# A change to a kernel

A Trainium2 kernel in Tile. Each change is traced through the code before it is run; then its result is given, and at the end why.

## The inputs

From the reference program:

~~~python
D_MODEL = 1024
BATCH = 1
SEQ = 512
DEPTH = 2
DEC_BATCH = 8
DEC_SEQ = 16
PAST_LEN = 256
CHUNK = 64
N_PREV_CHUNKS = 8
WINDOW = N_PREV_CHUNKS * CHUNK
BAND = (N_PREV_CHUNKS + 1) * CHUNK
N_HEADS = 8
HEAD_DIM = 64
ATTN_W = N_HEADS * HEAD_DIM
CONV_W = 512
CONV_K = 3
REL_CLIP = 128
N_REL = 2 * REL_CLIP + 1
D_FF = 2816
EPS = 1e-6
NEG_INF = -1e30
IN_COLS = 3 * CONV_W + 3 * ATTN_W + 2 * D_MODEL
kernel_name = "hybrid_shortconv_chunkband_macaron_step"
_drawn_inputs = setup_inputs
def setup_inputs(seed: int = 0) -> dict:
    key = jax.random.key(seed)
    ks = jax.random.split(key, 24)
    f32 = jnp.float32
    kv_rows = min(WINDOW, PAST_LEN)
    def nrm(k, shape, scale):
        return jax.random.normal(k, shape, f32) * scale
    def gain(k, shape):
        return 1.0 + 0.02 * jax.random.normal(k, shape, f32)
    return {
        "x_prompt": nrm(ks[0], (BATCH, SEQ, D_MODEL), 1.0),
        "x_sample": nrm(ks[1], (DEC_BATCH, DEC_SEQ, D_MODEL), 1.0),
        "cache_k": nrm(ks[2], (DEPTH, DEC_BATCH, kv_rows, N_HEADS, HEAD_DIM), 1.0),
        "cache_v": nrm(ks[3], (DEPTH, DEC_BATCH, kv_rows, N_HEADS, HEAD_DIM), 1.0),
        "state_conv": nrm(ks[4], (DEPTH, DEC_BATCH, CONV_K - 1, CONV_W), 1.0),
        "norm_ffn1": gain(ks[5], (DEPTH, D_MODEL)),
        "w_ffn1_gu": nrm(ks[6], (DEPTH, D_MODEL, 2 * D_FF), D_MODEL ** -0.5),
        "w_ffn1_down": nrm(ks[7], (DEPTH, D_FF, D_MODEL), D_FF ** -0.5),
        "norm_mix": gain(ks[8], (DEPTH, D_MODEL)),
        "w_in": nrm(ks[9], (DEPTH, D_MODEL, IN_COLS), D_MODEL ** -0.5),
        "b_gate": nrm(ks[10], (DEPTH, 2 * D_MODEL), 0.02),
        "w_conv": nrm(ks[11], (DEPTH, CONV_K, CONV_W), CONV_K ** -0.5),
        "rel_bias": nrm(ks[12], (DEPTH, N_HEADS, N_REL), 0.1),
        "w_conv_out": nrm(ks[13], (DEPTH, CONV_W, D_MODEL), CONV_W ** -0.5),
        "w_attn_out": nrm(ks[14], (DEPTH, ATTN_W, D_MODEL), ATTN_W ** -0.5),
        "w_o": nrm(ks[15], (DEPTH, D_MODEL, D_MODEL), D_MODEL ** -0.5),
        "norm_ffn2": gain(ks[16], (DEPTH, D_MODEL)),
        "w_ffn2_gu": nrm(ks[17], (DEPTH, D_MODEL, 2 * D_FF), D_MODEL ** -0.5),
        "w_ffn2_down": nrm(ks[18], (DEPTH, D_FF, D_MODEL), D_FF ** -0.5),
        "norm_final": gain(ks[19], (D_MODEL,)),
    }
def setup_inputs(seed=0):
    import zlib
    import numpy as np
    out = dict(_drawn_inputs(seed))
    spreads = {}
    factors = {'norm_ffn1': 3.304,
     'b_gate': 29.241,
     'rel_bias': 20.466,
     'norm_ffn2': 5.412,
     'norm_final': 8.049}
    for name, (base, spread) in spreads.items():
        noise = np.random.default_rng([zlib.crc32(name.encode()), seed]).standard_normal(out[name].shape)
        drawn = base * np.exp(spread * noise) if base else spread * noise
        out[name] = __import__('jax').numpy.asarray(drawn.astype(out[name].dtype))
    for name, factor in factors.items():
        out[name] = (out[name] * factor).astype(out[name].dtype)
    return out
~~~

## The kernel

This version passes the check below. Parts that the changes do not touch are left out, as marked.

~~~python
from contextlib import ExitStack
import numpy as np
import concourse.bass as bass
import concourse.tile as tile
from concourse import mybir
from concourse._compat import with_exitstack
from concourse.masks import make_identity
F32 = mybir.dt.float32
F32R = mybir.dt.float32r
AF = mybir.ActivationFunctionType
ALU = mybir.AluOpType
PSUM = bass.MemoryType.PSUM
P = 128
D = 1024
L = 2
SEQ = 512
NB = 8
TS = 16
T = SEQ + NB * TS
HT = T // 2
# ... lines 21 to 23 left out
AW = H * HD
CW = 512
FF = 2816
KT = D // P
FT = FF // P
FH = FT // 2
CT = CW // P
CHUNK = 64
CLIP = 128
CH = 1024
EPS = 1e-6
NEG = -1e30
USEG = 2 + TS
NP = KT // 2
NT = T // P
# ... lines 39 to 45 stand in the diff
O_BG = O_GF + KT
O_WC = O_BG + L * 2 * KT
O_ST = O_WC + L * 3 * CT
NSM = O_ST + L * CT * NB * 2
def chunk_at(name, j):
    at = 0
    for n in FFNS[name][0]:
        if j < at + n:
            return at, n
        at += n
def by_seven(name, j):
    at, n = chunk_at(name, j)
    return n == 4 and at >= FFNS[name][1] and at + n < FT
def ffn_order(name):
    chunks, plain = FFNS[name]
    out, held, j0 = [], [], 0
    for n in chunks:
        ms = list(range(KT)) if held else []
        step = max(2, -(-KT // n))
# ... lines 65 to 72 stand in the diff
        held = list(range(j0, j0 + n))
        j0 += n
    return out + [("cut", None)] + [("down", [(m, held)]) for m in range(KT)]
def mixer_order():
    mix = lambda *rows: ("mix", rows)
    out = [("v", None)] + [mix(("q", p), ("k", p)) for p in range(AW // P)]
    for c in range(0, CT, 2):
        out += [mix(("C", c + i), ("V", c + i)) for i in range(2)] + [mix(("B", c), ("B", c + 1))]
    gates = [mix(("g", m), ("g", m + 1)) for m in range(0, 2 * KT, 2)]
    out += gates[:2] + [("co", m) for m in range(4)]
    for i, g in enumerate(gates[2:]):
# ... lines 84 to 86 left out
def kinds():
    out = []
    def plain(n):
        out.extend([8] * (n // 8) + [n % 8] * (n % 8 > 0))
    def ffn(name):
        held = 0
        for what, a in ffn_order(name):
            if what == "gu":
                plain(held)
                held = 0
                out.append("gu")
            elif what == "std":
                held += 2 * KT
            elif what == "cut":
                plain(held)
                held = 0
            elif what == "rows":
                plain(held)
                held = 0
                out.append("gu")
            else:
                held += sum(len(js) for _, js in a)
        plain(held)
    for l in range(L):
        ffn(f"a{l}")
        held = 0
        for what, _ in mixer_order():
            if what == "mix":
                plain(held)
                held = 0
                out.append("mix")
            else:
                held += {"v": KT * AW // P, "o": KT}.get(what, CT)
        plain(held)
        ffn(f"b{l}")
# ... lines 122 to 124 left out
def halves(t):
    return t.rearrange("p (a b) -> p a b", a=2)
@with_exitstack
def trunk(ctx: ExitStack, tc: tile.TileContext, xin, wst, small, pbias, samplebias, kcache, vcache,
          yout, ko, vo, co):
    nc = tc.nc
    PE, DVE, ACT, POOL, SP = nc.tensor, nc.vector, nc.scalar, nc.gpsimd, nc.sync
    cp = ctx.enter_context(tc.tile_pool(name="cp", bufs=1))
    xp = ctx.enter_context(tc.tile_pool(name="xp", bufs=1))
    hp = ctx.enter_context(tc.tile_pool(name="hp", bufs=KT))
    wp = ctx.enter_context(tc.tile_pool(name="wp", bufs=3))
    tp = ctx.enter_context(tc.tile_pool(name="tp", bufs=4))
    sp = ctx.enter_context(tc.tile_pool(name="sp", bufs=2))
    ps = ExitStack()
    banks = {}
    def layout(name, pairs):
        ps.close()
        banks.clear()
        for tag, n in (("acc", 2 * pairs), ("pr", 4 - 4 * pairs), ("att", 4)):
# ... lines 144 to 146 left out
    ORDERED = {mybir.EngineType.PE, mybir.EngineType.DVE, mybir.EngineType.Activation}
    def acc(name):
        return banks["acc"].tile([P, 2, 512], F32, tag="acc", name=name)
# ... lines 150 to 157 left out
        DVE.tensor_tensor(out=lo, in0=src, in1=hi.bitcast(F32), op=ALU.subtract)
# ... lines 159 to 172 left out
            raw = wp.tile([P, CH], F32, tag="raw", name=f"raw{n}", bufs=3)
# ... lines 174 to 177 left out
        DVE.tensor_tensor(out=out, in0=a, in1=b, op=ALU.add)
# ... lines 179 to 181 left out
    def source(i):
        if i >= len(slabs):
            return None
        if i not in sources:
# ... lines 186 to 191 left out
            else:
# ... lines 193 to 198 left out
                elif arg == 1:
                    flush()
# ... lines 201 to 205 left out
                elif arg == 2:
                    if kind == "gu":
# ... lines 208 to 214 left out
    def prep(i):
# ... lines 216 to 219 left out
        hi = wp.tile([P, CH], F32R, tag="whi", name=f"whi{i}", bufs=3)
        lo = wp.tile([P, CH], F32R, tag="wlo", name=f"wlo{i}", bufs=3)
        ready.append((hi, lo))
        o = 0
        for src, c in parts:
            d = slice(o, o + c.stop - c.start)
            o = d.stop
            ACT.copy(hi[:, d], src[:, c])
            pending.append((lo[:, d], src[:, c], hi[:, d]))
    def flush():
        for lo, src, hi in pending:
            DVE.tensor_tensor(out=lo, in0=src, in1=hi.bitcast(F32), op=ALU.subtract)
        pending.clear()
    used = [0]
    def slab(hold=False):
        flush()
        i = used[0]
        used[0] += 1
        while len(ready) < min(i + 2, len(slabs)):
            prep(len(ready))
            flush()
        prep(i + 2)
        if not hold:
            flush()
        return ready[i], slabs[i]
    def ahead():
        source(len(ready))
    def begin():
        prep(used[0] + 2)
# ... lines 249 to 254 left out
    class Tiles:
        def __init__(self):
            self.cur = None
            self.at = self.n = 0
        def take(self):
            if self.at == self.n:
                self.cur, (kind, _, width) = slab(hold[0])
                assert kind == "plain"
                self.at, self.n = 0, width // P
            j = self.at
            self.at += 1
            return tuple(c[:, j * P : (j + 1) * P] for c in self.cur)
# ... lines 267 to 282 stand in the diff
            pass
    def block(ps, s, half, ops, ks, start, stop):
        for kp in ks:
            w = [z[:, (half * NP + kp) * P : (half * NP + kp + 1) * P] for z in s]
            xh, xl = ops(kp)
            for j, (a, b) in enumerate(((w[0], xh), (w[0], xl), (w[1], xh))):
                PE.matmul(ps, a, b, start=start and kp == 0 and j == 0,
                          stop=stop and kp == NP - 1 and j == 2, skip_group_check=True)
    sm = cp.tile([P, NSM], F32, name="sm")
# ... lines 292 to 299 left out
    less = cp.tile([P, L * KT], F32, name="less")
    POOL.tensor_scalar(out=less, in0=sm[:, O_GM : O_GM + L * KT], scalar1=-1.0, scalar2=None, op0=ALU.mult)
# ... lines 302 to 305 left out
            raws.append(wp.tile([P, CH], F32, tag="raw", name="raw0", bufs=3))
# ... lines 307 to 309 left out
    def norm(name, goff, ssum):
        out = []
        for k in range(KT):
# ... lines 313 to 315 left out
            ACT.activation(hi, x[k], AF.Copy, scale=g)
            DVE.scalar_tensor_tensor(out=lo, in0=x[k], scalar=g, in1=hi.bitcast(F32),
                                     op0=ALU.mult, op1=ALU.subtract)
# ... lines 319 to 333 left out
        def spread():
            for a in range(2):
                c = slice(a * HT, (a + 1) * HT)
                ps = pr(f"nbc{name}_{a}")[:, :HT]
                PE.matmul(ps, ones, ssum[:, c], start=True, stop=True)
                ACT.copy(st.rr[:, c], ps)
        return out, st, (sums, spread)
    class Stats:
# ... lines 342 to 345 left out
        def sums(self, parts, ps):
            self.ps = ps
            for c in range(NT):
                for i, z in enumerate(parts):
                    PE.matmul(ps[:, c : c + 1], z[:, c * P : (c + 1) * P], ones[:, 0:1],
                              start=i == 0, stop=i == len(parts) - 1)
        def roots(self):
            ACT.activation(self.s, self.ps[:, :NT], AF.Sqrt, bias=epst[:, 0:1], scale=1.0 / D)
# ... lines 354 to 360 left out
        DVE.tensor_tensor(out=halves(out), in0=two(ps), in1=halves(rr), op=ALU.mult)
    class Expand(Stats):
# ... lines 363 to 370 left out
        def final(self, m, square=True):
# ... lines 372 to 378 left out
            else:
                O = self.fp.tile([P, 5, HT], F32, name=f"xo{n}", tag="odd", bufs=1)
            E = self.E
# ... lines 382 to 386 left out
            B = O[:, 3:5] if odd else E[:, 0:3:2]
# ... lines 388 to 418 left out
        def flush(self):
            for lo, src, hi in self.late:
                DVE.tensor_tensor(out=lo, in0=src, in1=hi.bitcast(F32), op=ALU.subtract)
            self.late.clear()
        def weights(self, m):
# ... lines 424 to 460 left out
    def opening(fp, name, goff, n, put, tails):
        ACT.copy(early, epst)
        ex = Expand(fp, name, goff, None)
        h = []
        whi, wlo = (wp.tile([P, CH], F32R, tag=f"w{t}", name=f"w{t}0", bufs=3) for t in ("hi", "lo"))
# ... lines 466 to 482 left out
        us, gs, ps = [], [], []
# ... lines 484 to 504 left out
        at = {2: {4: begun}, 3: {1: lambda: ex.spread([att(f"nbc{name}_{a}")[:, :HT] for a in range(2)])}}
        for i in range(2 * n):
# ... lines 507 to 510 left out
            if i == 0:
                for k in range(KT):
# ... lines 513 to 516 left out
                    if k == 4:
                        flush()
# ... lines 519 to 525 left out
            flush()
# ... lines 527 to 532 left out
        ahead()
        begin()
        out(2 * n - 1)
        def parts(j, u):
# ... lines 537 to 539 left out
            put(j, (hi, lo))
        for j in sorted(range(n), key=lambda j: j < 2):
            tails.append(lambda j=j: parts(j, us[j]))
        ex.rest = None
        return ex
    def seven(n, bank, X, c1, u2, c5, first, second, third, last):
        def new(i):
            return bank(f"m{i}{n}")[:, :HT]
        def mul(ps, s, half, x, start):
            for ks in (range(NP // 2), range(NP // 2, NP)):
                block(ps, s, half, x, ks, start, True)
                yield
        def weights():
            with tc.high_priority(offset=150):
                return chunk()
        s, pa = weights(), new("a")
        yield from mul(pa, s, 0, X["11"], True)
        with soon():
            ACT.copy(c1, pa)
        pb = new("b")
        yield from mul(pb, s, 1, X["21"], True)
        with soon():
            first(pb)
        s = weights()
        yield from mul(pa, s, 0, X["N6"], False)
        with soon():
            ACT.copy(u2, pa)
        pc = new("c")
        yield from mul(pc, s, 1, X["T5"], True)
        with soon():
            ACT.copy(c5, pc)
        s = weights()
        yield from mul(pa, s, 0, X["T7"], False)
        with soon():
            second(pa)
        yield from mul(pc, s, 1, X["22"], False)
        with soon():
            third(pc)
        s = weights()
# ... lines 579 to 585 stand in the diff
        def mul(ps, s, half, x, ks, start, stop):
# ... lines 587 to 593 stand in the diff
        c1, u2 = (z[:, i] for i, z in enumerate([cap("c1_")] * 2))
        c5 = cap("c5_")[:, 0]
        rho = ex.rho
        if first:
            new = not ex.known
            s0, s1 = quiet(), quiet()
            mul(pa, s0, 0, X11, every, True, True)
            ACT.copy(c1, pa)
            if ex.rest:
                ex.rest()
            flush()
# ... lines 605 to 607 left out
            for t in tails[:2]:
                t()
            mul(pc, s1, 1, XT5, every, True, True)
            ACT.copy(c5, pc)
            if new:
                mul(pb, s0, 1, X21, most, True, True)
                mul(pa, s1, 0, XN6, most, False, True)
                mul(pb, s0, 1, X21, end, True, True)
                mul(pa, s1, 0, XN6, end, False, True)
            else:
                mul(pa, s1, 0, XN6, every, False, True)
                mul(pb, s0, 1, X21, every, True, True)
            ACT.copy(u2, pa)
            add(u[:, t1], pb, c1)
            for t in tails[2:]:
                t()
            tails.clear()
            s2 = quiet()
            prep(len(ready))
            flush()
            def third():
                mul(pc, s2, 1, X22, every, False, True)
                add(u[:, t2], pc, u2)
            if new:
                third()
                ex.total(acc(f"nps{n}")[:, 0])
# ... lines 634 to 636 left out
            mul(pa, s2, 0, XT7, every, False, True)
            add(g[:, t2], pa, c5)
            flush()
            if new:
                nbc = acc(f"nbc{n}")
                ex.spread([nbc[:, a, :HT] for a in range(2)])
            DVE.tensor_tensor(out=g[:, t2], in0=g[:, t2], in1=rho[:, t2], op=ALU.mult)
            if not new:
                third()
                prep(len(ready))
                flush()
            s3 = slab(True)[0]
        else:
            s0 = quiet()
            mul(pa, s0, 0, X11, every, True, True)
            ACT.copy(c1, pa)
            prep(used[0] + 1)
            spot("e1a")
            for t in tails:
                t()
            tails.clear()
            spot("e1b")
            flush()
            spot("e1c")
            mul(pb, s0, 1, X21, every, True, True)
            add(u[:, t1], pb, c1)
            s1 = slab(True)[0]
            spot("e2")
            flush()
            mul(pa, s1, 0, XN6, every, False, True)
            ACT.copy(u2, pa)
            spot("e3")
            mul(pc, s1, 1, XT5, every, True, True)
            ACT.copy(c5, pc)
            s2 = slab(True)[0]
            spot("e4")
            mul(pa, s2, 0, XT7, every, False, True)
            add(g[:, t2], pa, c5)
            DVE.tensor_tensor(out=g[:, t2], in0=g[:, t2], in1=rho[:, t2], op=ALU.mult)
            flush()
            spot("e5")
            ahead()
            mul(pc, s2, 1, X22, every, False, True)
            add(u[:, t2], pc, u2)
            s3 = slab(True)[0]
            ahead()
            spot("e6")
        mul(pa, s3, 0, XT4, every, False, True)
        DVE.tensor_tensor(out=g[:, t1], in0=pa, in1=rho[:, t1], op=ALU.mult)
        ACT.activation(g, g, AF.Silu, scale=-1.0)
# ... lines 687 to 694 stand in the diff
            if pair:
                pair.product(n, u, g, hi, lo)
            else:
                DVE.tensor_tensor(out=u, in0=u, in1=g, op=ALU.mult)
# ... lines 699 to 705 stand in the diff
    class Pair:
# ... lines 707 to 715 stand in the diff
                E = self.E = self.fp.tile([P, 3, HT], F32, name=f"de{n}", tag="even", bufs=1)
                DVE.tensor_tensor(out=E[:, 0:3:2], in0=halves(u), in1=halves(g), op=ALU.mult)
                DVE.tensor_tensor(out=E[:, 1], in0=E[:, 0], in1=E[:, 2], op=ALU.subtract)
                flush()
                self.parts(halves(hi), halves(lo), E[:, 0:2])
            else:
                O = self.O = self.fp.tile([P, 5, HT], F32, name=f"do{n}", tag="odd", bufs=1)
                DVE.tensor_tensor(out=O[:, 3:5], in0=halves(u), in1=halves(g), op=ALU.mult)
                flush()
                self.parts(halves(hi), halves(lo), O[:, 3:5])
                self.later.append(self)
# ... lines 727 to 733 stand in the diff
            self.X = {X11: (hi[:, :HT], lo[:, :HT]), XT5: (hi[:, HT:], lo[:, HT:])}
        def odd(self, hi, lo):
            self.X.update({X21: (hi[:, :HT], lo[:, :HT]), X22: (hi[:, HT:], lo[:, HT:])})
        def rest(self):
            E, O = self.E, self.O
            for o, a, b in ((XN6, E[:, 1], O[:, 4]), (XT4, O[:, XN6], O[:, 3])):
                DVE.scalar_tensor_tensor(out=O[:, o], in0=a, scalar=-1.0, in1=b,
                                         op0=ALU.mult, op1=ALU.subtract)
# ... lines 742 to 755 stand in the diff
        C = [att(f"dc{n}_{u}")[:, :HT] for u in range(2)]
        banks2 = lambda z: [z[:, u, :HT] for u in range(2)]
        t1, t2 = slice(0, HT), slice(HT, T)
        def mul(ps, s, half, x, start):
            for u in range(2):
                for i, pair in enumerate(pairs):
                    kp = half * NP + 2 * u + i
                    w = [z[:, kp * P : (kp + 1) * P] for z in s]
                    xh, xl = pair.X[x]
                    for j, (a, b) in enumerate(((w[0], xh), (w[0], xl), (w[1], xh))):
                        PE.matmul(ps[u], a, b, start=start and i == 0 and j == 0,
                                  stop=i == 1 and j == 2, skip_group_check=True)
        def stage(name, src, scale=0.5):
            z = fp.tile([P, 2, HT], F32, tag="cap", name=f"{name}{n}", bufs=5)
            if isinstance(src, list):
                for u in range(2):
                    ACT.activation(z[:, u], src[u], AF.Copy, scale=scale)
            else:
                ACT.activation(z, two(src), AF.Copy, scale=scale)
            return z
        def send(z, r, c):
            for u in range(2):
                POOL.dma_start(x[ms[2 * u + r]][:, c], z[:, u], accum_op=ALU.add)
        def take(src, r, c, scale=0.5):
            for u in range(2):
                xs = x[ms[2 * u + r]][:, c]
# ... lines 782 to 833 stand in the diff
                turned = after is not None and not end
                pair = None
                if by_seven(name, a):
                    i, odd = divmod(a - chunk_at(name, a)[0], 2)
# ... lines 838 to 846 stand in the diff
                down_rows(fp, f"{name}_{js[0]}_{ms[0]}", ms, [pairs[j] for j in js[::2]], tails, later)
                continue
            js = a[0][1]
            if js[0] == last or len(a) * len(js) >= KT:
                for t in tails:
                    t()
                tails.clear()
            if after is not None and js[0] == last:
                nxt = nxt or after()
            if end and js[0] == last:
# ... lines 857 to 864 stand in the diff
                DVE.scalar_tensor_tensor(out=halves(x[m]), in0=two(pd), scalar=0.5,
                                         in1=halves(x[m]), op0=ALU.mult, op1=ALU.add)
                if not done:
                    flush()
                if nxt:
                    nxt.final(m)
# ... lines 871 to 876 stand in the diff
             tc.tile_pool(name=f"op{l}", bufs=1, reuse_waits="tile") as op:
            yas = yp.tile([P, CT, T], F32, name=f"ya{l}")
            h, st, stats = norm(f"m{l}", O_GM + l * KT, yas[:, 0, :])
            rr = st.rr
            ycp = [yp.tile([P, 2, T], F32, name=f"yc{l}_{c}") for c in range(CT // 2)]
            ycs = [z[:, i] for z in ycp for i in range(2)]
            spool[0] = op
            ops = Operands(l, op, h, ycs, [yas[:, c, :] for c in range(1, CT)])
            t1, t2 = slice(0, HT), slice(HT, T)
            cs = st.caps[:, t1], st.caps[:, t2], op.tile([P, HT], F32, name=f"c5{l}")
            gates = {}
            def sigmoid(g, m, scale=1.0):
                bg = O_BG + l * 2 * KT + m
                ACT.activation(g, g, AF.Sigmoid, bias=sm[:, bg : bg + 1], scale=scale)
            layout(f"a{l}", 0)
            with tc.tile_pool(name=f"mp{l}", bufs=2, reuse_waits="tile") as mp:
                cn = mp.tile([P, CT, 2 * (1 + NB)], F32, name=f"cn{l}", bufs=1)
                rr2 = mp.tile([P, T], F32, name=f"rr2{l}", bufs=1)
                def pair(n, *given):
                    return seven(f"{l}_{n}", pr, ops.X, *cs, *given)
                def upper(u):
                    return lambda pb: add(u[:, t1], pb, cs[0]), lambda pc: add(u[:, t2], pc, cs[1])
                def lower(g, scale=-1.0):
                    def by(c, src):
                        DVE.scalar_tensor_tensor(out=g[:, c], in0=src, scalar=scale, in1=rr[:, c],
                                                 op0=ALU.mult, op1=ALU.mult)
                    def second(pa):
                        add(g[:, t2], pa, cs[2])
                        by(t2, g[:, t2])
                    return second, lambda pa: by(t1, pa)
                def both(n, u, g, third, last, scale=-1.0):
                    (up1, up2), (lo2, lo1) = upper(u), lower(g, scale)
# ... lines 909 to 911 left out
                    def end2(pa):
                        lo1(pa)
                        last()
                    return pair(n, up1, lo2, end1, end2)
# ... lines 916 to 921 left out
                def others():
                    DVE.tensor_tensor(out=rr2, in0=rr, in1=rr, op=ALU.mult)
                    for c in range(0, CT, 2):
                        for i in range(c, c + 2):
                            yield from conv(l, i, pair, upper, cs[2], rr2, cn, ycs[i])
# ... lines 927 to 930 left out
                        def last():
                            DVE.tensor_tensor(out=ycs[c + 1], in0=ycs[c + 1], in1=g, op=ALU.mult)
                        yield from both(f"b{c}", u, g, third, last)
                    POOL.dma_start(co[l], cn)
                    yield from gate_pair(0)
                with tc.manual_schedule(engines={mybir.EngineType.PE}):
                    attention(l, h, st, stats, ops, mp, yas, ycp, both, others())
            layout(f"g{l}", 1)
            with tc.tile_pool(name=f"gp{l}", bufs=1, reuse_waits="tile") as gp, \
                 tc.manual_schedule(engines=ORDERED):
                hold[0] = True
                mo = outputs(l, gp, ops.X, st, cs, ycs, yas, sigmoid, gates)
        ex = after(st)
        with tc.manual_schedule(engines=ORDERED):
# ... lines 945 to 954 left out
    class Operands:
        def __init__(self, l, pool, h, first, second):
            self.l, self.h = l, h
            self.ts = [tuple(pool.tile([P, 3, HT], F32R, name=f"t{i}{l}_{kp}") for i in ("hi", "lo"))
                       for kp in range(NP)]
            self.a = [halves(z) for z in first]
            self.b = [halves(second[kp % len(second)]) for kp in range(NP)]
            t1, t2 = slice(0, HT), slice(HT, T)
# ... lines 963 to 981 left out
        def late(self, kp):
            a, b = self.a[kp], self.b[kp]
            _, go, no = self.gains(kp)
# ... lines 985 to 989 left out
    def outputs(l, gp, X, st, cs, ycs, yas, sigmoid, gates):
        rr, t1, t2 = st.rr, slice(0, HT), slice(HT, T)
        spare = [gp.tile([P, 2, T], F32, name=f"mm{l}_{i}") for i in range(2)]
        mm = ycs + [spare[i // 2][:, i % 2] for i in range(CT)]
        X11, X21, X22, XN6, XT5, XT7, XT4 = (X[i] for i in ("11", "21", "22", "N6", "T5", "T7", "T4"))
        c1, u2, c5 = cs
# ... lines 996 to 1031 left out
            hi, lo = (pool.tile([P, T], F32R, tag=f"{tag}{i}", name=f"{name}{i}") for i in ("hi", "lo"))
# ... lines 1033 to 1047 left out
        def take(y, name, srcs):
            for c, src in enumerate(srcs):
                y.append(parts(gp, f"y{c}", f"{name}{l}_{c}", src))
# ... lines 1051 to 1056 left out
        for m in range(4, 2 * KT, 2):
            gate_pair(m, (lambda: take(ya, "ya", [yas[:, c, :] for c in range(CT)])) if m == KT else None)
            y = yc if m < KT else ya
            last = m == 2 * KT - 2
# ... lines 1061 to 1064 left out
    def attention(l, h, norms, stats, ops, mp, yas, ycp, both, others):
# ... lines 1066 to 1068 left out
        NQ = SEQ // P
# ... lines 1070 to 1072 left out
        ks = mp.tile([P, npair, NB * TS], F32, name=f"ks{l}", bufs=1)
# ... lines 1074 to 1097 left out
        for c in range(KT // 2):
            wh, wl = chunk()
            for kk in range(2):
                if (c, kk) in ((2, 0), (3, 1)):
                    stats[c - 2]()
                xh, xl = h[2 * c + kk]
# ... lines 1104 to 1117 left out
        for i, _ in enumerate(qk(0)):
# ... lines 1119 to 1123 left out
        weights = {}
# ... lines 1125 to 1162 left out
        def values(p):
            pt = [mp.tile([P, offs[-1] + SEQ], F32, name=f"pt{l}_{2 * p + e}", tag="pt") for e in range(2)]
            at = [sum(P * (NQ - i) for i in range(j)) for j in range(NQ)]
# ... lines 1166 to 1204 left out
        held, ptx = {}, [None]
        def sscores(b):
# ... lines 1207 to 1215 left out
            rows = slice(b * TS, (b + 1) * TS)
# ... lines 1217 to 1287 left out
    def conv(l, c, pair, upper, c5, rr2, cn, y):
        n = f"{l}_{c}"
        t1, t2 = slice(0, HT), slice(HT, T)
# ... lines 1291 to 1294 left out
        first, half = upper(ct)
# ... lines 1296 to 1317 left out
    class Final:
# ... lines 1319 to 1322 left out
        def all(self, ops):
            ws = [[tiles.take() for _ in ops] for m in range(KT)]
            flush()
            rr = sp.tile([P, PARTS[0].stop], F32, tag="rr", name="frr", bufs=2)
            A, B = PARTS
# ... lines 1328 to 1331 left out
            for m in range(KT):
                self.product(1, m, ops, ws[m])
                if m == 1:
                    self.ps = att("npsf0")[:, : A.stop // P]
                    for b in range(A.stop // P):
                        for i, z in enumerate(ends):
                            PE.matmul(self.ps[:, b : b + 1], z[:, b * P : (b + 1) * P], ones[:, 0:1],
                                      start=i == 0, stop=i == 1)
                    self.root(0)
                if m == 4:
                    ACT.copy(rr, self.spread(0))
                if m == 5:
                    self.ps = acc("npsf1")[:, :, 0]
# ... lines 1345 to 1347 left out
                self.take(1, m, m < 4)
                if m == 2:
                    self.turn(0)
                for k in {5: (0,), 6: (1, 2)}.get(m, ()):
                    self.out(k, A, rr)
            self.add(self.sq, False, True)
            self.root(1)
            for k in range(3, 6):
                self.out(k, A, rr)
            self.turn(1)
            for k in range(6, KT):
                self.out(k, A, rr)
            ps = self.spread(1)
            for k in range(KT):
                self.out(k, B, ps)
        def product(self, a, m, ops, ws):
            n = PARTS[a].stop - PARTS[a].start
            self.pd = att(f"pdf{a}_{m}")[:, :n]
            for k, ((xh, xl), (wh, wl)) in enumerate(zip(ops, ws)):
                for j, (w, z) in enumerate(((wh, xh), (wh, xl), (wl, xh))):
                    PE.matmul(self.pd, w, z[:, PARTS[a]], start=k == 0 and j == 0,
                              stop=k == len(ops) - 1 and j == 2)
        def take(self, a, m, added):
            xm = x[m][:, PARTS[a]]
            DVE.scalar_tensor_tensor(out=xm, in0=self.pd, scalar=0.5, in1=xm, op0=ALU.mult, op1=ALU.add)
            self.sq = self.ssum[a] if m == 0 else tmp(f"sqf{a}_{m}")[:, : xm.shape[1]]
            ACT.activation(self.sq, xm, AF.Square)
            if m and added:
                add(self.ssum[a], self.ssum[a], self.sq)
        def add(self, z, start=False, stop=False):
            for b in range(2):
                PE.matmul(self.ps[:, b : b + 1], z[:, b * P : (b + 1) * P], ones[:, 0:1],
                          start=start, stop=stop)
        def root(self, a):
            cs = slice(PARTS[a].start // P, PARTS[a].stop // P)
            ACT.activation(self.st.s[:, cs], self.ps, AF.Sqrt,
                           bias=epst[:, 0:1], scale=1.0 / D)
# ... lines 1385 to 1388 left out
        def spread(self, a):
            ps = att(f"nbcf{a}")[:, : PARTS[a].stop - PARTS[a].start]
            PE.matmul(ps, ones, self.ssum[a], start=True, stop=True)
            return ps
        def out(self, k, c, rr):
            DVE.scalar_tensor_tensor(out=x[k][:, c], in0=x[k][:, c], scalar=sm[:, O_GF + k : O_GF + k + 1],
                                     in1=rr, op0=ALU.mult, op1=ALU.mult)
            (ACT if c == PARTS[1] and k % 2 else SP).dma_start(yout[:, k, c], x[k][:, c])
    fp = ExitStack()
    def open_pool(name):
        pool[0] = fp.enter_context(tc.tile_pool(name=name, bufs=1, reuse_waits="tile"))
    layout("f", 1)
    for l in range(L):
# ... lines 1402 to 1420 stand in the diff
    k, m = w.shape
    return w.reshape(k // P, P, m // P, P).transpose(2, 0, 1, 3)
def _stream(i):
    def chunks(tiles):
        if not tiles:
            return np.zeros((0, P, CH), np.float32)
        t = np.concatenate([z.reshape(-1, P, P) for z in tiles])
        t = np.concatenate([t, np.zeros((-len(t) % 8, P, P), t.dtype)])
        return t.reshape(-1, 8, P, P).transpose(0, 2, 1, 3).reshape(-1, P, CH)
    out = []
    for l in range(L):
        def ffn(name, gu, down):
            g, u = _cols(gu[:, :FF]), _cols(gu[:, FF:])
            d = _cols(down)
            parts, held = [], []
            for what, a in ffn_order(name):
                if what == "gu":
                    if held:
                        parts.append(chunks(held))
                    held = []
                    parts.append(chunks([z[a][o::2] for z in (u, g) for o in range(2)]))
                elif what == "std":
                    held += [g[a], u[a]]
                elif what == "cut":
                    parts.append(chunks(held))
                    held = []
                elif what == "rows":
                    parts.append(chunks(held))
                    held = []
                    ms, js = a
                    parts.append(chunks([d[m][js[0] + o : js[-1] + 1 : 2] for r in range(2)
                                         for o in range(2) for m in ms[r::2]]))
                else:
                    held += [d[m][js[0] : js[-1] + 1] for m, js in a]
            return np.concatenate(parts + [chunks(held)])
        out.append(ffn(f"a{l}", i["w_ffn1_gu"][l], i["w_ffn1_down"][l]))
        w = i["w_in"][l]
        B, C, V, q, k, v, g = np.split(w, np.cumsum([CW, CW, CW, AW, AW, AW]), axis=1)
        q, k = _cols(q), _cols(k)
        rows = {"q": q, "k": k, "B": _cols(B), "C": _cols(C), "V": _cols(V), "g": _cols(g),
                "co": _cols(i["w_conv_out"][l]), "ao": _cols(i["w_attn_out"][l]), "o": _cols(i["w_o"][l])}
        held = []
        for what, m in mixer_order():
            if what == "v":
                out.append(v.reshape(KT // 2, 2, P, AW).transpose(0, 2, 1, 3).reshape(-1, P, CH))
            elif what == "mix":
                out.append(chunks(held))
                held = []
                out.append(chunks([rows[name][a][o::2] for name, a in m for o in range(2)]))
            else:
                held.append(rows[what][m])
        out.append(chunks(held))
        out.append(ffn(f"b{l}", i["w_ffn2_gu"][l], i["w_ffn2_down"][l]))
    return np.concatenate(out)
def _layout(inputs):
# ... lines 1476 to 1480 left out
    st = i["state_conv"].reshape(L, NB, 2, CT, P).transpose(4, 0, 3, 1, 2).reshape(P, -1)
# ... lines 1482 to 1488 left out
    sbias = sbias.reshape(L, P, PAST + TS)
    kc = i["cache_k"].reshape(L, NB, PAST, H // 2, P).transpose(0, 1, 4, 3, 2)
# ... lines 1491 to 1528 left out
~~~

## The check

Each version is built for the chip and then run in the instruction-level simulator with its race detector on. The run must end, and the outputs must be finite and agree with the reference within bounds. A version can fail by a data race, a semaphore race, a deadlock, NaN or inf, wrong values, a read of memory that it has not written, or a refusal by the build. The simulator fills memory that was never written with NaN and refuses most reads of bytes that still belong to an earlier tile. Tile gives a tile its slot at its first write; tiles of one tag take their slots in the order in which the code first writes them, while other ready work may be reordered; a deadlock over slots is found when the kernel is built.

## Change 1, to the kernel above

~~~diff
--- before.py
+++ after.py
@@ -39,7 +39,10 @@
 FFNS = {"a0": ((4, 2, 4, 4, 4, 4), 4), "b0": ((2, 4, 4, 4, 8), 0),
         "a1": ((2, 4, 4, 4, 4, 4), 0), "b1": ((2, 4, 4, 4, 5, 3), 0)}
 PARTS = slice(0, 3 * P), slice(3 * P, T)
-TURNS = (('d1c', 'e1a', 'e1b'), ('e3', 'e4', 'e7'))
+TURNS = (('r0d1bx', 'g3e1a', 'g3e1b', 'g3e1b', 'g3e1b'), ('g0e3', 'g1e1b', 'g1e3', 'g1e3', 'g1e3'), ('g2e3', 'g2e4', 'g2e7', 'g2e7', 'g2e7'), ('g0e3', 'g0e4', 'g0e7', 'g0e7', 'g0e7'))
+TAKE = (2, 3, 4)
+DSPOT = ({'begin': 'd1b', 'tail': 'd1b', 'flush': 'd1b'}, {'begin': 'd1b', 'tail': 'd4', 'flush': 'd1b'})
+ROWS = (1, 2)
 XT4, XN6, XT7, X21, X22, X11, XT5 = range(7)
 UW = 2 + SEQ + NB * USEG
 O_G1, O_GM, O_G2, O_GF = 0, L * KT, 2 * L * KT, 3 * L * KT
@@ -65,8 +68,9 @@
         for j in range(j0, j0 + n):
             out.append(("std" if j < plain else "gu", j))
             if ms and by_seven(name, held[0]):
-                out.append(("rows", (ms[:4], held)))
-                ms = ms[4:]
+                if j - j0 in ROWS:
+                    out.append(("rows", (ms[:4], held)))
+                    ms = ms[4:]
             elif ms:
                 out.append(("down", [(m, held) for m in ms[:step]]))
                 ms = ms[step:]
@@ -267,16 +271,18 @@
     tiles = Tiles()
     def soon():
         return tc.high_priority(offset=300)
+    def multiply(ps, ws, xs, first, last):
+        (wh, wl), (xh, xl) = ws, xs
+        for j, (w, x) in enumerate(((wh, xh), (wh, xl), (wl, xh))):
+            for a in range(2):
+                PE.matmul(ps[:, a, :HT], w, x[:, a * HT : (a + 1) * HT],
+                          start=first and j == 0, stop=last and j == 2)
     def steps(ps, ops, at=()):
         n = len(ops)
         for k, (xh, xl) in enumerate(ops):
             if k in at:
                 at[k]()
-            wh, wl = tiles.take()
-            for j, (w, x) in enumerate(((wh, xh), (wh, xl), (wl, xh))):
-                for a in range(2):
-                    PE.matmul(ps[:, a, :HT], w, x[:, a * HT : (a + 1) * HT],
-                              start=k == 0 and j == 0, stop=k == n - 1 and j == 2)
+            multiply(ps, tiles.take(), (xh, xl), k == 0, k == n - 1)
             yield
     def product(ps, ops, at=()):
         for _ in steps(ps, ops, at):
@@ -579,7 +585,7 @@
         yield from mul(pa, s, 0, X["T4"], False)
         with soon():
             last(pa)
-    def gate_up(fp, n, ex, first, turned, tails, put, j, pair, later):
+    def gate_up(fp, n, ex, first, turned, tails, put, j, pair, later, at):
         pa, pb, pc = (att(f"p{i}{n}")[:, :HT] for i in "abc")
         def cap(name):
             return fp.tile([P, 2, HT], F32, tag="cap", name=f"{name}{n}", bufs=5)
@@ -587,7 +593,7 @@
             block(ps, s, half, lambda kp: tuple(z[:, x] for z in ex.ops[kp]), ks, start, stop)
         def spot(name):
             for p in later:
-                p.go(name)
+                p.go(f"g{at}{name}")
         every, most, end = range(NP), range(NP - 1), range(NP - 1, NP)
         g, u = tmp(f"g{n}"), tmp(f"u{n}")
         t1, t2 = slice(0, HT), slice(HT, T)
@@ -687,8 +693,9 @@
         spot("e7")
         flush()
         spot("e8")
-        def tail():
-            begin()
+        def tail(weights=True):
+            if weights:
+                begin()
             DVE.tensor_tensor(out=g, in0=g, in1=rho, op=ALU.mult)
             hi = hp.tile([P, T], F32R, tag="hhi", name=f"ahi{n}")
             lo = hp.tile([P, T], F32R, tag="hlo", name=f"alo{n}")
@@ -699,7 +706,8 @@
                 flush()
                 split(hi, lo, u)
             put(j, (hi, lo))
-            ahead()
+            if weights:
+                ahead()
         tails.append(tail)
         if first and turned:
             tails.append(ex.inverse)
@@ -707,9 +715,11 @@
         def __init__(self, fp, name, i, later, spots):
             self.fp, self.name, self.i, self.later, self.spots = fp, name, i, later, spots
             self.E = None
+        def low(self, lo, hi, z):
+            DVE.tensor_tensor(out=lo, in0=z, in1=hi.bitcast(F32), op=ALU.subtract)
         def parts(self, hi, lo, z):
             ACT.copy(hi, z)
-            DVE.tensor_tensor(out=lo, in0=z, in1=hi.bitcast(F32), op=ALU.subtract)
+            self.low(lo, hi, z)
         def product(self, n, u, g, hi, lo):
             odd = self.E is not None
             if not odd:
@@ -727,7 +737,7 @@
                 self.work, self.step = self.rest(), 0
             (self.odd if odd else self.even)(hi, lo)
         def go(self, spot):
-            while self.step < 3 and self.spots[self.step] == spot:
+            while self.step < 5 and self.spots[self.step] == spot:
                 next(self.work)
                 self.step += 1
         def even(self, hi, lo):
@@ -742,14 +752,17 @@
             DVE.tensor_tensor(out=O[:, XT7], in0=O[:, 4], in1=E[:, 2], op=ALU.subtract)
             yield
             hi, lo = (hp.tile([P, T], F32R, tag=f"h{i}", name=f"t{i}{self.name}") for i in ("hi", "lo"))
-            th, tl = (self.fp.tile([P, HT], F32R, tag=f"t4{i}{self.i}", name=f"t4{i}{self.name}", bufs=1)
+            ACT.copy(halves(hi), O[:, 1:3])
+            yield
+            self.low(halves(lo), halves(hi), O[:, 1:3])
+            self.X.update({XN6: (hi[:, :HT], lo[:, :HT]), XT7: (hi[:, HT:], lo[:, HT:])})
+            yield
+            hi, lo = (self.fp.tile([P, HT], F32R, tag=f"t4{i}{self.i}", name=f"t4{i}{self.name}", bufs=1)
                       for i in ("hi", "lo"))
-            ACT.copy(halves(hi), O[:, 1:3])
-            ACT.copy(th, O[:, 0])
+            ACT.copy(hi, O[:, 0])
             yield
-            for l, h, z in ((halves(lo), halves(hi), O[:, 1:3]), (tl, th, O[:, 0])):
-                DVE.tensor_tensor(out=l, in0=z, in1=h.bitcast(F32), op=ALU.subtract)
-            self.X.update({XN6: (hi[:, :HT], lo[:, :HT]), XT7: (hi[:, HT:], lo[:, HT:]), XT4: (th, tl)})
+            self.low(lo, hi, O[:, 0])
+            self.X[XT4] = hi, lo
             yield
     def down_rows(fp, n, ms, pairs, tails, later):
         A, B = acc(f"da{n}"), acc(f"db{n}")
@@ -782,52 +795,84 @@
                 DVE.scalar_tensor_tensor(out=xs, in0=src[u], scalar=scale, in1=xs, op0=ALU.mult, op1=ALU.add)
         def spot(name):
             for p in later:
-                p.go(name)
+                p.go(f"r{ms[0] // 4}{name}")
+        def evacuate(i, src, r, c, scale=0.5):
+            if i in TAKE:
+                take(banks2(src) if not isinstance(src, list) else src, r, c, scale)
+            else:
+                send(stage(f"c{i}_", src, scale), r, c)
+        def at(name):
+            spot(name)
+            if name == DSPOT[ms[0] // 4]["begin"]:
+                begin()
+            if name == DSPOT[ms[0] // 4]["tail"]:
+                for t in tails:
+                    t(False)
+                tails.clear()
+            if name == DSPOT[ms[0] // 4]["flush"]:
+                flush()
+            spot(name + "x")
         s0 = quiet()
+        at("d0")
         mul(banks2(A), s0, 0, X11, True)
-        spot("d1a")
-        send(stage("c1_", A), 0, t1)
+        at("d1a")
+        c1 = stage("c1_", A)
+        if 2 not in TAKE:
+            send(c1, 0, t1)
         prep(used[0] + 1)
-        spot("d1b")
-        for t in tails:
-            t()
-        tails.clear()
-        flush()
-        spot("d1c")
+        at("d1b")
         mul(banks2(B), s0, 1, X21, True)
-        send(stage("p2_", B), 0, t1)
+        at("d1c")
+        evacuate(2, B, 0, t1)
+        if 2 in TAKE:
+            send(c1, 0, t1)
         s1 = slab(True)[0]
         flush()
-        spot("d2")
+        at("d2")
         mul(banks2(A), s1, 0, XN6, False)
         u2 = stage("u2_", A)
-        spot("d3")
+        at("d3")
         mul(C, s1, 1, XT5, True)
         c5 = stage("c5_", C, -0.5)
         s2 = slab(True)[0]
-        spot("d4")
+        at("d4")
         mul(banks2(A), s2, 0, XT7, False)
-        take(banks2(A), 1, t2, -0.5)
+        evacuate(7, A, 1, t2, -0.5)
         send(c5, 1, t2)
         flush()
+        at("d5")
         ahead()
         mul(C, s2, 1, X22, False)
-        take(C, 0, t2)
+        evacuate(3, C, 0, t2)
         send(u2, 0, t2)
         s3 = slab(True)[0]
+        at("d6")
         ahead()
         mul(banks2(A), s3, 0, XT4, False)
-        send(stage("c4_", A, -0.5), 1, t1)
+        evacuate(4, A, 1, t1, -0.5)
+        at("d7")
         flush()
+        at("d8")
     def ffn(name, fp, ex, goff, after, end=False):
         act, tails, later, pairs = {}, [], [], {}
+        first_two = FFNS[name][0][-1] == 4
         nxt = None
         chunks, plain = FFNS[name]
         last = FT - chunks[-1]
         hold[0] = True
+        mode = ExitStack()
+        free = min(j for j in range(FT) if by_seven(name, j)) + 2, last + 9
+        def order(engines):
+            mode.close()
+            mode.enter_context(tc.manual_schedule(engines=engines))
+        order(ORDERED)
         if plain:
             ex = opening(fp, name, goff, plain, act.__setitem__, tails)
         for what, a in ffn_order(name):
+            if what == "gu" and a == free[0]:
+                order({mybir.EngineType.PE})
+            if what == "gu" and a == free[1] or what == "cut":
+                order(ORDERED)
             if what in ("std", "cut"):
                 continue
             if what == "gu":
@@ -838,9 +883,10 @@
                     if not odd:
                         at = chunk_at(name, a)[0]
                         rows = at and by_seven(name, at - 1)
-                        pairs[a] = Pair(fp, f"{name}_{a}", i, later, TURNS[0 if rows and not i else 1])
+                        pairs[a] = Pair(fp, f"{name}_{a}", i, later, TURNS[i if rows else i + 2])
                     pair = pairs[a - odd]
-                gate_up(fp, f"{name}_{a}", ex, a == plain, turned, tails, act.__setitem__, a, pair, later)
+                gate_up(fp, f"{name}_{a}", ex, a == plain, turned, tails, act.__setitem__, a, pair, later,
+                        a - chunk_at(name, a)[0])
                 continue
             if what == "rows":
                 ms, js = a
@@ -857,8 +903,18 @@
                 nxt.all([act[j] for j in js])
                 break
             for m, js in a:
-                pd = acc(f"pd{name}_{js[0]}_{m}")
-                product(pd, [act[j] for j in js])
+                if js[0] == last and m < 2 and first_two:
+                    if m == 0:
+                        two_pd = [acc(f"pd{name}_{js[0]}_{i}") for i in range(2)]
+                        ws = [[tiles.take() for _ in js] for i in range(2)]
+                        for ks in (js[:-1], js[-1:]):
+                            for p, w in zip(two_pd, ws):
+                                for j in ks:
+                                    multiply(p, w[j - js[0]], act[j], j == js[0], j == js[-1])
+                    pd = two_pd[m]
+                else:
+                    pd = acc(f"pd{name}_{js[0]}_{m}")
+                    product(pd, [act[j] for j in js])
                 done = nxt and m == KT - 1
                 if nxt:
                     nxt.weights(m)
@@ -871,6 +927,7 @@
         hold[0] = False
         if not nxt:
             flush()
+        mode.close()
         return nxt
     def mixer(l, after):
         with tc.tile_pool(name=f"yp{l}", bufs=1, reuse_waits="tile") as yp, \
@@ -1402,19 +1459,17 @@
         if l == 0:
             open_pool("fp")
             ex = None
-        with tc.manual_schedule(engines=ORDERED):
-            ffn(f"a{l}", pool[0], ex, O_G1, None)
+        ffn(f"a{l}", pool[0], ex, O_G1, None)
         fp.close()
         def after(st):
             open_pool(f"fp{l}")
             return Expand(pool[0], f"b{l}", O_G2 + l * KT, st)
         ex = mixer(l, after)
-        with tc.manual_schedule(engines=ORDERED):
-            if l < L - 1:
-                ex = ffn(f"b{l}", pool[0], ex, 0,
-                         lambda: Expand(pool[0], f"a{l + 1}", O_G1 + (l + 1) * KT, ex))
-            else:
-                ffn(f"b{l}", pool[0], ex, 0, Final, True)
+        if l < L - 1:
+            ex = ffn(f"b{l}", pool[0], ex, 0,
+                     lambda: Expand(pool[0], f"a{l + 1}", O_G1 + (l + 1) * KT, ex))
+        else:
+            ffn(f"b{l}", pool[0], ex, 0, Final, True)
     fp.close()
     ps.close()
 def _cols(w):
~~~

### Trace

1. Hunks in order:
   - TURNS becomes four five-step tuples; TAKE, DSPOT and ROWS are new.
   - `ffn_order` emits "rows" at trips 1 and 2 of the next chunk, not 0 and 1.
   - `multiply` is factored out of `steps`.
   - `gate_up` gains `at`, and its spots become `g{at}…`. `tail(weights)` can skip `begin`/`ahead`.
   - `Pair.rest` has five yields and touches tags `hhi`/`hlo` and `t4hi*`/`t4lo*`.
   - `down_rows` moves its tails, swaps which results go by DVE or by accumulating DMA, and touches `cap`, banks A/B/C and x.
   - `ffn` switches manual scheduling and interleaves two `acc` tiles for the first two last-chunk outputs.
   - The outer `manual_schedule` blocks go.

2. Are all eight output rows still emitted?
   - With a `by_seven` held chunk, trip 0 emits nothing, trip 1 takes `ms[:4]`, trip 2 the other four, and trip 3 finds `ms` empty.
   - Chunks following a `by_seven` chunk have length 4, 8 (b0) or 5 (b1), always at least 3.
   - `kinds`, `_stream` and `ffn` all walk `ffn_order`, so the weight stream moves with the code.

3. Do the five steps match five yields? `rest` yields after XT7, the `hi` copy, its `low`, the t4 copy and its `low`. `go` stops at `self.step < 5`, and each tuple has five names, so there is no StopIteration and no index past the end.

4. Are the turned operands made before the rows read them? Take middle chunk a1, 6..9, whose previous chunk uses rows.
   - Gates 6 and 7 are g0 and g1; gate 7 runs the tail of 6. Rows 0 runs the tail of 7 at "d1b", which starts `work`; "d1bx" follows in the same `at` call and performs step 0. The rest runs at g3e1a and g3e1b.
   - Pair 1 (gates 8, 9): the tail of 8 runs in rows 1 at "d4", the tail of 9 in the next g0 between e1a and e1b. Its steps are g0e3, g1e1b and g1e3 three times.
   - The next rows come after that g1, so XN6, XT7 and XT4 exist in `pair.X`.
   - First chunk 2..5: the two held plain activations give `len(a) * len(js)` = 4 < 8, so "down" runs no tails. Gate 4 (g2) runs the tail of 3, and g2e3, g2e4, g2e7 follow. Pair 1 uses the next g0. All names are reached.

5. Do the `bufs=1` tiles collide?
   - E of pair 0 is last read in step 0 (r0d1bx); pair 1 writes its E at r1 d4. E of pair 1 ends at g0e3, and the next E is written in g1's tails.
   - O of pair 0 ends at g3e1b; pair 1's O comes in the next g0. That O ends at g1e3; the next is written at r0 d1b.
   - t4 of pair 0 is rewritten at g3e1b, after rows 1 has issued its XT4 matmuls. Each reuse waits only on earlier code.

6. Does `hp` with 8 slots deadlock?
   - At g1 of a new chunk: pair 0's three tiles, pair 1's two activations, the new g0 activation, then pair 1's turned tile make 7. Rows 0 adds the eighth.
   - Rows 1 needs a ninth at "d4". Two held activations must be free by then: the even tiles hold only X11 and XT5, and `mul(C, s1, 1, XT5, True)` precedes `at("d4")`. Their last readers are earlier on PE, so the ninth write can proceed.
   - The tenth (g3e1a) follows all of rows 1. The last chunk of b0 has 8 activations, which fit after rows 1 has released its six.

7. Does `begin` at d1b form a cycle over the weight slots? The copy into the next slab waits at most for s0's second half, `mul(banks2(B), s0, 1, X21, True)`, which needs only X21 and s0, both already made. The old tail called `begin` at this same place. `t(False)` omits only `begin` and a prefetch `ahead`; the lines of `prep` are partly left out, but the printed `slab` prepares any missing slab. Tails present at rows are only `gate_up` tails, since the opening's lambdas and `ex.inverse` are consumed earlier, so `False` lands in the right parameter.

8. Evacuation: TAKE = (2, 3, 4).
   - B goes to (0, t1) by DVE with 0.5, then c1 is sent there. A after XT7 goes to (1, t2) staged with -0.5, then c5. C goes to (0, t2), then u2. The last A goes to (1, t1) with -0.5. Destinations and signs equal the old ones.
   - An accumulating DMA beside another access to the same bytes is dangerous on this chip: the Trainium skill's DMA page says such a write can be lost without a completion wait. Here both sides touch tracked x tiles, and Tile puts the wait between the DVE write and the DMA.
   - DVE takes one PSUM input and one SBUF input, which is legal. `cap` holds c1, u2, c5 and c7: four of five slots, and the gate's two are last read earlier.

9. Interleaved outputs: `first_two` holds for a0 and a1, where `after` is None, so `nxt` claims no `acc` tile. Two tiles of tag `acc` come from `2 * pairs` = 2, and the passing rows already hold A and B together. Eight `take()` calls in m-then-j order read the same eight tiles as before. Starts fall on `js[0]` and stops on `js[-1]`, each group in its own banks, so no start clears the other's bits.

10. Does releasing DVE and ACT from manual order break anything? From `free[0]` (4 in a1) only PE is fixed; dependencies are still tracked per tile. Tags keep code order for first writes, and step 6 shows each `hp` slot waits on earlier code. "cut" restores ORDERED, and `mode.close()` ends it before the mixer. `free[1]` is 23 to 28, never reached.

11. No fault was found. The riskiest access is the ninth `hhi`/`hlo` write at r1 d4, closed by the XT5 matmuls standing before it. Residual doubt lies with the scheduler's freedom on DVE and ACT and with the unseen `prep` lines. The forecast is a pass.

Verdict before the run: it passes the check (chance of passing: 79 in 100).

### Result

The version passed the check.

## Why change 1 passed

A near version deadlocked:

~~~text
DeadlockException: Deadlock detected!
Tile raw31_2020 (needed by I-2021, InstDMACopy from kernel.py::177) is waiting for a slot of tag 'raw' of pool 'wp' (bufs=3); all of that tag's slots are held by raw28_1848, raw29_1866, raw30_1955.
Tile doa0_9_1949 (needed by I-1950, InstTensorTensor from kernel.py::729) is waiting for a slot of tag 'odd' of pool 'fp' (bufs=1); all of that tag's slots are held by doa0_7_1610.
If the tiles on a line above must be live at the same time, raise bufs= for their tag or give some of them another tag.
  line 1536, in kernel: with tile.TileContext(nc) as tc:
~~~

From that version to this one (the hunks that bear on the fault; 11 others are left out):

~~~diff
--- before.py
+++ after.py
@@ -40,7 +40,8 @@
         "a1": ((2, 4, 4, 4, 4, 4), 0), "b1": ((2, 4, 4, 4, 5, 3), 0)}
 PARTS = slice(0, 3 * P), slice(3 * P, T)
-TURNS = (('d3x', 'd5', 'd5', 'e1b', 'e1b'), ('e3', 'e4', 'd1b', 'd1b', 'd1b'))
-TAKE = (7, 3)
-DSPOT = {'begin': 'd1b', 'tail': 'd3', 'flush': 'd1b'}
+TURNS = (('r0d1bx', 'g3e1a', 'g3e1b', 'g3e1b', 'g3e1b'), ('g0e3', 'g1e1b', 'g1e3', 'g1e3', 'g1e3'), ('g2e3', 'g2e4', 'g2e7', 'g2e7', 'g2e7'), ('g0e3', 'g0e4', 'g0e7', 'g0e7', 'g0e7'))
+TAKE = (2, 3, 4)
+DSPOT = ({'begin': 'd1b', 'tail': 'd1b', 'flush': 'd1b'}, {'begin': 'd1b', 'tail': 'd4', 'flush': 'd1b'})
+ROWS = (1, 2)
 XT4, XN6, XT7, X21, X22, X11, XT5 = range(7)
 UW = 2 + SEQ + NB * USEG
@@ -68,6 +69,7 @@
             out.append(("std" if j < plain else "gu", j))
             if ms and by_seven(name, held[0]):
-                out.append(("rows", (ms[:4], held)))
-                ms = ms[4:]
+                if j - j0 in ROWS:
+                    out.append(("rows", (ms[:4], held)))
+                    ms = ms[4:]
             elif ms:
                 out.append(("down", [(m, held) for m in ms[:step]]))
@@ -590,5 +594,5 @@
         def spot(name):
             for p in later:
-                p.go(name)
+                p.go(f"g{at}{name}")
         every, most, end = range(NP), range(NP - 1), range(NP - 1, NP)
         g, u = tmp(f"g{n}"), tmp(f"u{n}")
@@ -792,5 +796,5 @@
         def spot(name):
             for p in later:
-                p.go(name)
+                p.go(f"r{ms[0] // 4}{name}")
         def evacuate(i, src, r, c, scale=0.5):
             if i in TAKE:
@@ -865,7 +884,8 @@
                         at = chunk_at(name, a)[0]
                         rows = at and by_seven(name, at - 1)
-                        pairs[a] = Pair(fp, f"{name}_{a}", i, later, TURNS[0 if rows and not i else 1])
+                        pairs[a] = Pair(fp, f"{name}_{a}", i, later, TURNS[i if rows else i + 2])
                     pair = pairs[a - odd]
-                gate_up(fp, f"{name}_{a}", ex, a == plain, turned, tails, act.__setitem__, a, pair, later)
+                gate_up(fp, f"{name}_{a}", ex, a == plain, turned, tails, act.__setitem__, a, pair, later,
+                        a - chunk_at(name, a)[0])
                 continue
             if what == "rows":
~~~

The place most easily broken is the one `odd` tile, created with `tag="odd", bufs=1`: pair 1 may write its O only after the last read of pair 0's O.

The near version's message names it: `doa0_9` waits for the slot held by `doa0_7`. In a0, chunk 6..9 is the first seven-product chunk, so `TURNS[0 if rows and not i else 1]` gave pair 0 `('e3', 'e4', 'd1b', 'd1b', 'd1b')`. Its last three steps, which read O again, waited for `d1b` in `down_rows`. The tail of gate 9 writes pair 1's O inside gate 10, before those rows. The kernel before change 1 runs `ffn` with DVE in manual order; the printed hunks do not show the near version's setting. In that order the later subtractions that read O stand behind the write that waits for them. The `raw` wait in the message is likely a consequence.

Here `TURNS[i if rows else i + 2]` gives pair 0 of that chunk `('g2e3', 'g2e4', 'g2e7', 'g2e7', 'g2e7')`. All five steps end in gate 8. In later chunks pair 0 ends at `g3e1b`, again before the next g0. The prefixes in `p.go(f"g{at}{name}")` and `p.go(f"r{ms[0] // 4}{name}")` tie each step to one gate or one rows call of a chunk.

The deciding rule, that a slot is reused only after the earlier tile's accessors, comes from the code and the message. The freer DVE and ACT order is not shown to be needed (not run separately).

On a chip. No chip run of this version is shown, and a pass in the simulator leaves that open.

The trace in hindsight. The forecast was right. Step 5 decided it, together with step 4: it ends pair 0's O at g3e1b before pair 1's O in the next g0. For the first chunk, where the near version locked, the proof is step 4's g2e3, g2e4, g2e7; step 5 does not repeat that lifetime.

Recounted: free[1] is 27, 23, 27 and 28 against FT = 22; the ninth hhi write comes at r1 d4, after XT5.

Step 11 called that ninth write the riskiest access; the near version locked on the odd tile instead. Step 7 rested partly on `prep` lines left out. The pass settles the doubts over `prep` and over the freed DVE and ACT order for the build and the simulator only.

To carry over. When the steps that read a bufs=1 tile are moved to named later points, list for each kind of chunk, the first included, where the last read falls and where the next tile of that tag is first written. The read must come first in code order where it and that write are on one engine whose order is fixed.
